# A change to a kernel

A Trainium2 kernel in raw Bass. Each change is traced through the code before it is run; then its result is given, and at the end why.

## The inputs

From the reference program:

~~~python
D_MODEL = 2048
BATCH = 1
SEQ = 256
DEPTH = 1
GMLP_WIDTH = 1024
GMLP_GROUPS = 8
GMLP_GROUP_DIM = GMLP_WIDTH // GMLP_GROUPS
CHUNK = 128
ATTN_HEADS = 8
HEAD_DIM = 128
ATTN_WIDTH = ATTN_HEADS * HEAD_DIM
Q_LORA_RANK = 512
IDX_HEADS = 16
IDX_HEAD_DIM = 64
IDX_ROPE_DIM = 32
INDEX_TOPK = 256
QUERY_BLOCK = 128
ROPE_THETA = 10000.0
FFN_HIDDEN = -(-8 * D_MODEL // (3 * 256)) * 256
N_MOD = 6
NORM_EPS = 1e-6
COL_UV = 0
COL_QLAT = COL_UV + 2 * GMLP_WIDTH
COL_K = COL_QLAT + Q_LORA_RANK
COL_V = COL_K + ATTN_WIDTH
COL_KIDX = COL_V + ATTN_WIDTH
COL_IDXW = COL_KIDX + IDX_HEAD_DIM
COL_GATE = COL_IDXW + IDX_HEADS
IN_COLS = COL_GATE + 2 * D_MODEL
DEPTH_2 = 2
N_A_LAYERS = DEPTH_2 // 2
N_B_LAYERS = DEPTH_2 - N_A_LAYERS
RMS_EPS = 1e-6
E_A = D_MODEL
POOL_WINDOWS = (2, 4, 8, 16)
N_POOL_GROUPS = len(POOL_WINDOWS)
POOL_GROUP_DIM = E_A // N_POOL_GROUPS
HEADS_PER_GROUP = D_MODEL // HEAD_DIM
DILATED_PAIRS = ((128, 1), (512, 4), (2048, 16))
NEG_INF = -1e30
def setup_inputs(seed=0):
    out = dict(first_inputs(seed))
    for name, value in second_inputs(seed + 1).items():
        if name != "x":
            out[name + "_2"] = value
    return out
def setup_inputs(seed=0):
    import zlib
    import numpy as np
    out = dict(_drawn_inputs(seed))
    spreads = {}
    factors = {'gmlp_ln_b': 8.0, 'kidx_ln_b': 5.438, 'norm_kv_2': 3.58, 'norm_b_2': 3.432}
    for name, (base, spread) in spreads.items():
        noise = np.random.default_rng([zlib.crc32(name.encode()), seed]).standard_normal(out[name].shape)
        drawn = base * np.exp(spread * noise) if base else spread * noise
        out[name] = __import__('jax').numpy.asarray(drawn.astype(out[name].dtype))
    for name, factor in factors.items():
        out[name] = (out[name] * factor).astype(out[name].dtype)
    return out
~~~

## The kernel

This version passes the check below. Parts that the changes do not touch are left out, as marked.

~~~python
from contextlib import ExitStack, contextmanager
import numpy as np
import concourse.bass as bass
from concourse import mybir
F32 = mybir.dt.float32
F32R = mybir.dt.float32r
BF16 = mybir.dt.bfloat16
ALU = mybir.AluOpType
ACT = mybir.ActivationFunctionType
AX_X = mybir.AxisListType.X
P = 128
TT = 2
T = TT * P
D = 2048
KD = D // P
N = 512
UNIT = 1024
RING = 4
# ... lines 19 to 23 left out
FFN = 5632
FT = FFN // N
# ... lines 26 to 28 left out
EPS = 1e-6
# ... lines 30 to 33 left out
START_BLOCKS = 8
LATE_BLOCKS = 16
# ... lines 36 to 41 left out
GATE_M, SCALE_F, SHIFT_F, GATE_F = (4 * (START_BLOCKS + 4 * i) for i in range(4))
A_UNITS = 4 * 19 + 8 + 8 * 8 + 4 * 8 + 4 * 8 + FT * 16 + 4 * (FK // 2) + 4 * 20 + 3 * 32
# ... lines 44 to 52 left out
MERGE0, OUT0, FFN0 = GATES0 + 64, GATES0 + 96, GATES0 + 128
# ... lines 54 to 57 left out
assert HEAD_AT[-1] + 5 < TURN0
FFN_MOD = 5
def spaced(first, units, n):
    return [first + i * units // n for i in range(n)]
LATE = spaced(GATES0 + 20, 44, 44) + spaced(MERGE0, 32, 30) + spaced(OUT0, 24, 22) + spaced(FFN0 + 8, 64, 32)
LATE_WIDE = LATE_BLOCKS // 2
assert len(LATE) == len(set(LATE)) == LATE_WIDE * KD and LATE == sorted(LATE)
START_AT = {q * PHASE + kt: (q + 1, kt) for q in range(QUARTERS - 1) for kt in range(KD)}
START_SLOTS, LATE_SLOTS = 6, 4
RING_LATE = (LATE_WIDE - 2) * KD
assert LATE[RING_LATE - 1] < FFN0 <= LATE[RING_LATE]
MODS = {unit: 1 for unit in LATE[RING_LATE:]}
LATE_SUMS = [LATE[b * KD + KD - 1] + 3 * half for b in range(LATE_WIDE) for half in range(2)]
TAKES = [unit + 5 for unit in LATE_SUMS]
RING_MODS = START_UNITS + RING_LATE
STREAM = RING_MODS + 2 * KD + A_UNITS
# ... lines 74 to 80 stand in the diff
COPIES_BEFORE_K2 = KEYS_COPIED[1] + 8 + HEADS1
class Counts:
    def __init__(self):
        self.n, self.turn, self.steps = {}, None, {}
    def at(self, name, div=1):
        n = self.n.get(name, 0) // div
        step = self.steps.get(name, 0)
        if self.turn is None or not step:
            return n
        assert step % div == 0
        return self.turn * (step // div) + n
    def up(self, name, k=1, div=1):
        self.n[name] = self.n.get(name, 0) + k
        return self.at(name, div)
    def slot(self, name, ring):
        assert self.turn is None or self.steps.get(name, 0) % ring == 0, name
        return self.n.get(name, 0) % ring
    @contextmanager
    def loop(self, engine, turns, **steps):
        first = dict(self.n)
# ... lines 101 to 105 left out
        done = {k: v - first.get(k, 0) for k, v in self.n.items() if v != first.get(k, 0)}
        assert done == steps, (done, steps)
        for k, s in steps.items():
            self.n[k] = first.get(k, 0) + turns * s
def two_blocks(nc, x_in, fm_in, row_in, table_in, mask1_in, mask2_in, pool_in, ws_in, kidx_in,
               wa, wb, wc, out):
    with ExitStack() as ctx:
        def sem(name):
            return ctx.enter_context(nc.semaphore(name))
        top = [nc.sbuf_base + 127 & ~127]
        def sb(name, shape, dt=F32, at=None):
            size = int(np.prod(shape[1:])) * (2 if dt == BF16 else 4)
            if at is None:
                at = top[0] + 31 & ~31
                top[0] = at + size
            return nc.alloc_sbuf_tensor_at(name, shape, dt, offset=at)
        raw = sb("raw", [P, RING, UNIT])
        hi = sb("hi", [P, RING, UNIT], F32R)
        lo = sb("lo", [P, RING, UNIT], F32R)
        x_at = top[0]
        x = sb("x", [P, TT, D])
        tok_at = top[0]
        tok = sb("tok", [P, 2, TT, N])
        junk_x = sb("junk_x", [P, TT, D], BF16, at=tok_at)
        junk = sb("junk", [P, TT, N], BF16)
        ident = sb("ident", [P, P])
        fm = sb("fm", [P, FM_COLS])
        modfm = sb("modfm", [P, 96])
        fA = sb("fA", [P, KD])
        fG = sb("fG", [P, KD])
        ropeC = sb("ropeC", [P, TT, HD])
        ropeS = sb("ropeS", [P, TT, HD])
        iropeC = sb("iropeC", [P, TT, IROPE])
        iropeS = sb("iropeS", [P, TT, IROPE])
        ones = sb("ones", [P, 1])
        ssq = sb("ssq", [P, TT])
        ssqp = sb("ssqp", [P, TT, 4])
# ... lines 143 to 148 stand in the diff
        esum = sb("esum", [P, TT])
        resum = sb("resum", [P, TT])
        best8 = sb("best8", [P, TT, 8])
        sgt = sb("sgt", [P, TT, N])
        h_at = top[0]
        Hh = sb("Hh", [P, KD, T], F32R)
        Hl = sb("Hl", [P, KD, T], F32R)
        free = top[0]
        KB = 1024
# ... lines 158 to 163 left out
        mergedh = sb("mergedh", [P, KD, T], F32R, at=free)
        mergedl = sb("mergedl", [P, KD, T], F32R, at=free + 16 * KB)
        sg_at = free + 32 * KB
        sg = sb("sg", [P, TT, 2 * D], at=sg_at)
        xn = sb("xn", [P, TT, D], at=sg_at)
# ... lines 169 to 175 left out
        mix = sb("mix", [P, TT, D], at=sg_at)
# ... lines 177 to 179 left out
        gm1 = sb("gm1", [P, D], at=sg_at + 16 * KB)
# ... lines 181 to 228 left out
        acc = ctx.enter_context(nc.psum_tensor("acc", [P, 4, N], F32))
# ... lines 230 to 237 left out
        raw_loaded = [sem(f"raw_loaded{i}") for i in range(RING)]
# ... lines 239 to 243 left out
        unit_split = sem("unit_split")
        hi_ready = sem("hi_ready")
        unit_used = sem("unit_used")
        acc_free = [sem(f"acc_free{i}") for i in range(4)]
# ... lines 248 to 259 left out
        ssq_ready = sem("ssq_ready")
# ... lines 261 to 269 left out
        idx_ready = sem("idx_ready")
        relu_ready = sem("relu_ready")
        relu_read = sem("relu_read")
        s_ready = sem("s_ready")
        att_ready = sem("att_ready")
        exp_ready = sem("exp_ready")
        p_ready = sem("p_ready")
        o_ready = sem("o_ready")
        gmlp_ready = sem("gmlp_ready")
# ... lines 279 to 286 stand in the diff
        def cols(start, n):
            return bass.ds(start, n) if not isinstance(start, int) else slice(start, start + n)
        def vec(name, k, n=1):
            return fm[:, cols(k + FM[name], n)]
        def late_sums(block):
            if block >= LATE_WIDE - 2:
                return (macc_end, macc_tok)[block % 2][:]
            return macc[:, block % 2, :]
        def part_at(part, tt):
# ... lines 296 to 302 left out
        def _(sp):
            sp.dma_start(fm[:], fm_in).then_inc(fm_loaded, 16)
            c = Counts()
            def load(src):
                s = c.slot("unit", RING)
                if c.n.get("unit", 0) >= RING:
                    sp.wait_ge(unit_split, c.at("unit") - (RING - 1))
                sp.dma_start(raw[:, s, 0:src.shape[-1]], src).then_inc(raw_loaded[s], 16)
# ... lines 311 to 315 left out
            def load_late(i):
                if i == 0:
                    sp.wait_ge(unit_used, RING + Q3B + 2)
# ... lines 319 to 348 left out
        def _(pool):
            pool.memset(ones[:], 1.0).then_inc(memory_set, 1)
# ... lines 351 to 355 left out
        def _(act):
            c = Counts()
            def split(units, n_wide=UNIT):
                for _ in range(units):
                    n = 4 * 80 if c.n.get("unit", 0) in NARROW else n_wide
                    c.up("raw", MODS.get(c.n.get("unit", 0), 0))
                    r, s = c.slot("raw", RING), c.slot("unit", RING)
                    act.wait_ge(raw_loaded[r], c.at("raw", RING) * 16 + 16)
                    c.up("raw")
                    act.wait_ge(unit_used, c.at("unit") + 1)
                    act.activation(hi[:, s, 0:n], raw[:, r, 0:n], ACT.Copy).then_inc(hi_ready, 1)
                    c.up("unit")
            def split_to(unit, n=UNIT):
                split(unit - c.n.get("unit", 0), n)
            def tile_done(ahead=RING):
                act.wait_ge(unit_used, c.at("unit") + (RING - ahead))
            def root():
                act.wait_ge(var_ready, c.up("var"))
                act.activation(std[:], var[:], ACT.Sqrt).then_inc(std_ready, 1)
            def take_hi(dst, k, b, gain=None, last=True):
                if gain is None:
                    ins = act.activation(dst[:, cols(k, 2), :], tb[:, b, :].rearrange("p (k t) -> p k t", k=2), ACT.Copy)
                else:
                    for j in range(2):
                        ins = act.activation(dst[:, cols(k + j, 1), :], tb[:, b:b + 1, j * T:(j + 1) * T], ACT.Copy,
                                             scale=gain(j))
# ... lines 382 to 387 left out
            def copy_tile(dst, k):
                for b in range(2):
                    act.wait_ge(tr_copy, c.up("copy"))
                    act.activation(dst[:, cols(k + 2 * b, 2), :], tb[:, b, :].rearrange("p (k t) -> p k t", k=2),
                                   ACT.Copy).then_inc(tb_free[b], 1)
            def read_out(dst_of, pair, func=ACT.Copy, scaled=False):
                for tt in range(TT):
                    ins = act.activation(dst_of(tt), acc[:, 2 * pair + tt, :], func,
                                         scale=rstd[:, tt:tt + 1] if scaled else 1.0)
                    ins.then_inc(acc_free[2 * pair + tt], 1)
            def square_tile(pair, col):
                tile_done(3)
                for tt in range(TT):
                    act.activation(junk[:, tt, :], acc[:, 2 * pair + tt, :], ACT.Square,
                                   accum_out=ssqp[:, tt, cols(col, 1)]).then_inc(evac, 1)
            def spread_rows(dst, banks=(2, 2, 2, 2)):
                for q, b in enumerate(banks):
                    act.wait_ge(row_ready, c.up("row"))
                    act.activation(dst[:, q * N:(q + 1) * N], tb[:, b, :], ACT.Copy).then_inc(tb_free[b], 1)
            def square_x():
                for i in range(2):
                    n = slice(i * D // 2, (i + 1) * D // 2)
                    for tt in range(TT):
                        act.wait_ge(x_ready, c.up("x"))
                        ins = act.activation(junk_x[:, tt, n], x[:, tt, n], ACT.Square, accum_out=ssqp[:, tt, i:i + 1])
                ins.then_inc(ssq_ready, 1)
            def finished(unit):
                act.wait_ge(unit_used, RING + unit + 1)
            def put_by(part):
                finished(2 + 2 * part + 1)
                for tt in range(TT):
                    b = 2 * (part % 2) + tt
                    act.activation(part_at(part, tt), acc[:, b, :], ACT.Copy).then_inc(acc_free[b], 1)
            def scale_in(q):
                act.wait_ge(fa_ready, q + 1)
                for k in range(4 * q, 4 * q + 4):
                    shift = 8 * q + 4 + k % 4
                    ins = act.activation(Hh[:, k, :] if q == 0 else xnT[:, k, :], xnT[:, k, :], ACT.Identity,
                                         scale=fA[:, k:k + 1], bias=modfm[:, shift:shift + 1])
# ... lines 427 to 436 left out
            ins.then_inc(ssq_ready, 1)
            root()
            act.wait_ge(rstd_ready, 1)
            for tt in range(TT):
                act.activation(xn[:, tt, :], x[:, tt, :], ACT.Copy, scale=rstd[:, tt:tt + 1]).then_inc(xn_ready, 1)
# ... lines 442 to 472 left out
            ins.then_inc(ssq_ready, 1)
# ... lines 474 to 476 left out
            act.activation(kxT[0:80, :], tb[0:80, 2, 0:T], ACT.Copy).then_inc(tb_free[2], 1)
            split_to(K3B)
            act.wait_ge(tr_copy, c.up("copy"))
            act.activation(kx[:], tb[:, 2, 0:TT * 80].rearrange("p (t n) -> p t n", t=TT), ACT.Copy).then_inc(tb_free[2], 1)
# ... lines 481 to 489 left out
            act.activation(kT2[64:128, 1, :], tb[64:128, 2, 0:T], ACT.Copy).then_inc(tb_free[2], 1)
# ... lines 491 to 501 left out
            for i in range(IH):
# ... lines 503 to 520 left out
                if i == 12:
                    root()
            for upto in range(GATES0 + 10, MERGE0 + 6):
# ... lines 524 to 527 left out
                if since_exp == 0 and 0 <= exp_of < HEADS1:
                    for tt, at in ((0, slice(T, T + P)), (1, slice(0, T))):
                        act.wait_ge(att_ready, c.up("att"))
                        ins = act.activation(att1[:, at], att1[:, at], ACT.Exp, bias=nmax[:, tt:tt + 1],
                                             accum_out=esum[:, tt:tt + 1])
                    ins.then_inc(exp_ready, 1)
                if since_turn == 0 and 0 <= turn_of < HEADS1:
                    act.wait_ge(tr_copy, c.up("copy"))
                    act.activation(pt1[:], tb[:, 1, 0:384], ACT.Copy).then_inc(tb_free[1], 1)
                if 0 <= upto - TURN0 - 4 < 6:
                    act.wait_ge(tr_split, c.up("split"))
                    take_hi(Hh, 2 * (upto - TURN0 - 4), (upto - TURN0) % 2)
                if upto >= MERGE0 + 4:
                    act.wait_ge(tr_split, c.up("split"))
                    take_hi(Hh, 12 + 2 * (upto - MERGE0 - 4), upto % 2)
                if since == 0 and n >= 0:
                    finished(GATES0 + 8 * n + 7)
                    read_out(lambda tt: sg[:, tt, n * N:(n + 1) * N], n % 2, ACT.Sigmoid)
            for j in range(4):
                split_to(MERGE0 + 8 * j + 14)
                take_hi_tile(mergedh, j * 4)
            for q in range(4):
# ... lines 550 to 580 stand in the diff
            spread_rows(gm2, (2, 3, 2, 3))
            for t in range(4):
                split(FK // 2 - 1)
                square_tile(t % 2, t)
                if t < 3:
                    split(1)
            root()
            split(1)
            act.wait_ge(x_ready, c.at("x") + 2 * TT)
            for k in range(KD // 2):
                act.wait_ge(tr_split, c.up("split"))
                take_hi(Hh, 2 * k, k % 4, lambda j: vec("norm_a", 2 * k + j))
            act.dma_start(poolM[:], pool_in).then_inc(pool_loaded, 16)
            act.dma_start(mask2[:], mask2_in).then_inc(mask_loaded, 16)
            square_x()
            root()
            act.wait_ge(rstd_ready, c.at("var"))
            with c.loop(act, 4, unit=20, raw=20, split=4) as g:
                split(8)
                tile_done()
                read_out(lambda tt: u[:, tt, :], 0, scaled=True)
# ... lines 602 to 607 left out
                read_out(lambda tt: sgt[:, tt, :], 1, ACT.Silu, scaled=True)
                split(4)
                take_hi_tile(zh, g * 4, lambda j: vec("scale_a", g * 4 + j))
            c.n["acc0"] = c.n["acc1"] = TILES_BEFORE_OUT_A // 2
            with c.loop(act, 2, unit=16, raw=16, split=4, acc0=1, acc1=1) as i:
                for e in range(2):
                    split(8)
                    n = c.up(f"acc{e}")
                    for tt in range(TT):
                        act.wait_ge(acc_free[2 * e + tt], n + 1)
# ... lines 618 to 627 left out
            act.wait_ge(rstd_ready, c.at("var"))
# ... lines 629 to 636 left out
            def attention(now=W, ahead=W):
# ... lines 638 to 643 left out
                for tt, at in ((1, slice(0, NG * T)), (0, slice(NG * T, NG * (T + P)))):
                    act.wait_ge(att_ready, c.up("att"))
                    ins = act.activation(att2[:, at], att2[:, at], ACT.Exp, bias=nmax[:, tt:tt + 1],
                                         accum_out=esum[:, tt:tt + 1])
# ... lines 648 to 650 left out
                act.activation(pt2[:], tb[:, 3, 0:384], ACT.Copy).then_inc(tb_free[3], 1)
# ... lines 652 to 666 left out
            for i in range(4):
                split(8 if i < 3 else 4)
                n = c.up(f"acc{i % 2}")
                for tt in range(TT):
                    act.wait_ge(acc_free[2 * (i % 2) + tt], n + 1)
# ... lines 672 to 675 left out
        def _(dve):
            c = Counts()
            def chain(ins):
                ins.then_inc(dve_chain, 1)
                dve.wait_ge(dve_chain, c.up("chain"))
            def split(units, n_wide=UNIT):
                for _ in range(units):
                    n = 4 * 80 if c.n.get("unit", 0) in NARROW else n_wide
                    if c.n.get("unit", 0) in TAKES:
                        add_up_block()
                    if c.n.get("unit", 0) in START_AT:
                        start_unit(*START_AT[c.n.get("unit", 0)])
                    if c.n.get("unit", 0) in LATE:
                        late_unit(LATE.index(c.n["unit"]))
                    r, s = c.slot("raw", RING), c.slot("unit", RING)
                    dve.wait_ge(hi_ready, c.up("unit"))
                    dve.tensor_tensor(lo[:, s, 0:n], raw[:, r, 0:n], hi[:, s, 0:n].bitcast(F32), ALU.subtract)\
                        .then_inc(unit_split, 1)
                    c.up("raw")
            def split_to(unit, n=UNIT):
                split(unit - c.n.get("unit", 0), n)
            def tile_done(ahead=RING):
                dve.wait_ge(unit_used, c.at("unit") + (RING - ahead))
            def late_unit(i):
# ... lines 700 to 705 left out
                else:
                    if block < LATE_WIDE - 2:
                        dve.wait_ge(mod_used, START_UNITS + i)
                    else:
                        dve.wait_ge(unit_split, c.n["late"])
# ... lines 711 to 714 left out
                else:
                    s = c.slot("raw", RING)
                    dve.wait_ge(raw_loaded[s], c.at("raw", RING) * 16 + 16)
# ... lines 718 to 724 left out
                else:
                    ins.then_inc(unit_split, 1)
                    c.n["late"] = c.up("raw")
            def add_up_block():
                dve.wait_ge(mod_read, c.at("took") + (QUARTERS + 2 + 1))
                dve.tensor_reduce(modfm[:, cols(c.at("took") * 4 + START_BLOCKS * 4, 4)],
                                  tb[:, 3, :].rearrange("p (q s) -> p q s", q=4), AX_X, ALU.add).then_inc(mod_taken, 1)
                c.up("took")
            def add_bias(start, n):
                dve.wait_ge(mod_taken, c.at("took") + QUARTERS)
                chain(dve.tensor_tensor(modfm[:, start:start + n], modfm[:, start:start + n], vec("b_mod", start, n), ALU.add))
            def gated_gain(gate, gain):
                dve.tensor_tensor(fG[:], modfm[:, gate:gate + KD], vec(gain, 0, KD), ALU.mult).then_inc(gate_ready, 1)
            def inverse_root():
                dve.wait_ge(std_ready, c.up("std"))
                dve.reciprocal(rstd[:], std[:]).then_inc(rstd_ready, 1)
                dve.wait_ge(rstd_ready, c.n["std"])
            def rms(n):
                dve.tensor_scalar(var[:], ssq[:], 1.0 / n, EPS, ALU.mult, ALU.add).then_inc(var_ready, 1)
                inverse_root()
            def sum_squares(parts=4):
                chain(dve.tensor_reduce(ssq[:], ssqp[:, :, 0:parts], AX_X, ALU.add))
# ... lines 747 to 757 left out
            def rotate(pair, dst, heads, dim, half, cos, sin, width=N, src=None):
# ... lines 759 to 761 left out
                for tt in range(TT):
# ... lines 763 to 770 left out
                    if src is None:
                        ins.then_inc(acc_free[2 * pair + tt], 1)
# ... lines 773 to 788 left out
            def take_lo_tile(dst, src_hi, k, gain=None, banks=(0, 1)):
                for i, b in enumerate(banks):
                    dve.wait_ge(tr_hi, c.up("hi"))
# ... lines 792 to 818 left out
            def start_input(q):
                dve.wait_ge(mod_read, 2 + q + 1)
                m, k = q * 8, q * 4
                dve.tensor_tensor(modfm[:, m:m + 8], tb[:, 3, m:m + 8], vec("b_mod", m, 8), ALU.add).then_inc(mod_taken, 1)
                dve.wait_ge(mod_taken, q + 1)
                dve.scalar_tensor_tensor(fA[:, k:k + 4], modfm[:, m:m + 4], 1.0, vec("g_pre_mix", k, 4),
                                         ALU.add, ALU.mult).then_inc(fa_ready, 1)
# ... lines 826 to 837 left out
            for kt in range(KD):
                start_unit(0, kt)
                if kt == 4:
                    dve.wait_ge(ssq_ready, c.up("ssq"))
# ... lines 842 to 846 left out
            def add_part(q, part, pair, last):
                dve.wait_ge(unit_used, RING + last + 1)
                for tt in range(TT):
                    dve.wait_ge(acc_free[2 * (part % 2) + tt], part // 2 + 2)
                    dve.tensor_tensor(part_at(part, tt), acc[:, 2 * pair + tt, :], part_at(part, tt), ALU.add)                        .then_inc(acc_free[2 * pair + tt], 1)
# ... lines 852 to 867 left out
            dve.wait_ge(ssq_ready, c.up("ssq"))
# ... lines 869 to 874 left out
            for tt in range(TT):
                dve.wait_ge(acc_free[tt], (QUARTERS - 1) * PARTS // 2 + 2)
# ... lines 877 to 902 left out
            for tt in range(TT):
                dve.wait_ge(acc_free[tt], (QUARTERS - 1) * PARTS // 2 + 3)
# ... lines 905 to 916 left out
            def add_uv(part):
                last = UV3 + 4 * (part - 4) + 1
                add_part(QUARTERS - 1, part, 1, last)
                dve.wait_ge(acc_free[3], TILES_BEFORE_GATES // 2 - 4 + part - 3 + 1)
                dve.sem_inc(uv_summed, 1)
# ... lines 922 to 926 left out
            for i in range(IH):
# ... lines 928 to 942 left out
                dve.scalar_tensor_tensor(score[:, keys[tt]], rl[:, tt, w:2 * w], weight(1), score[:, keys[tt]],
                                         ALU.mult, ALU.add).then_inc(relu_read, 1)
# ... lines 945 to 1009 left out
            for k in range(6):
                split_to(TURN0 + k + 5)
                dve.wait_ge(tr_hi, c.up("hi"))
                take_lo(Hl, Hh, 2 * k, k % 2)
            def merge_a(j):
                split_to(MERGE0 + 8 * j + 7)
                tile_done(3)
                for tt in range(TT):
                    dve.tensor_tensor(tok[:, j % 2, tt, :], acc[:, tt, :], sg[:, tt, cols(j * N, N)], ALU.mult)\
                        .then_inc(acc_free[tt], 1)
            def merge_b(j):
                split_to(MERGE0 + 8 * j + 11)
                tile_done(3)
                for tt in range(TT):
                    dve.tensor_tensor(sgt[:, tt, :], acc[:, 2 + tt, :], sg[:, tt, cols(j * N + D, N)], ALU.mult)\
                        .then_inc(acc_free[2 + tt], 1)
                for tt in range(TT):
                    dve.wait_ge(acc_free[2 + tt], j + (TILES_BEFORE_MERGE // 2 + 2))
                    ins = dve.tensor_tensor(tok[:, j % 2, tt, :], tok[:, j % 2, tt, :], sgt[:, tt, :], ALU.add)
                ins.then_inc(tok_ready, 1)
                split_to(MERGE0 + 8 * j + 14)
                take_lo_tile(mergedl, mergedh, j * 4)
            for k in range(2):
                split_to(MERGE0 + k + 5)
                dve.wait_ge(tr_hi, c.up("hi"))
                take_lo(Hl, Hh, 12 + 2 * k, k)
            add_bias(GATE_M, KD)
# ... lines 1037 to 1040 left out
            def gated_tile(dst, gains, pair, col):
                for tt in range(TT):
                    dve.wait_ge(evac, c.up("evac"))
                    dve.tensor_tensor(dst[:, tt, cols(col, N)], acc[:, 2 * pair + tt, :], gains[:, cols(col, N)], ALU.mult)\
                        .then_inc(acc_free[2 * pair + tt], 1)
            def add_normed(src):
                sum_squares()
                rms(D)
                for n in (slice(0, D // 2), slice(D // 2, D)):
# ... lines 1050 to 1070 stand in the diff
                    kt = 2 * k + j
                    ins = dve.tensor_scalar(sgt[:, k % 2, j * T:(j + 1) * T], tb[:, k % 4, j * T:(j + 1) * T], fA[:, kt:kt + 1],
                                            modfm[:, SHIFT_F + kt:SHIFT_F + kt + 1], ALU.mult, ALU.add)
# ... lines 1074 to 1086 stand in the diff
            with c.loop(dve, FT - FFN_MOD, unit=16, raw=16, hi=2) as n:
                hidden(n + FFN_MOD)
            split(FK // 2 - 1)
            for t in range(4):
                gated_tile(fmix, gm2, t % 2, t * N)
                if t < 3:
                    split(FK // 2)
            add_normed(fmix)
            split(1)
            for k in range(KD // 2):
                dve.wait_ge(tr_hi, c.up("hi"))
                take_lo(Hl, Hh, 2 * k, k % 4, lambda j: vec("norm_a", 2 * k + j))
            dve.wait_ge(ssq_ready, c.up("ssq"))
            sum_squares(2)
            rms(D)
            with c.loop(dve, 4, unit=20, raw=20, hi=4) as g:
# ... lines 1103 to 1110 left out
                take_lo_tile(zl, zh, g * 4, lambda j: vec("scale_a", g * 4 + j))
            with c.loop(dve, 2, unit=16, raw=16, hi=4) as i:
                for e in range(2):
# ... lines 1114 to 1116 left out
                    for tt in range(TT):
                        dve.tensor_tensor(tok[:, e, tt, :], acc[:, 2 * e + tt, :], x[:, tt, cols(t * N, N)], ALU.add)\
                            .then_inc(acc_free[2 * e + tt], 1)
                    for b in range(2):
                        k = t * 4 + 2 * b
                        dve.wait_ge(tr_hi, c.up("hi"))
# ... lines 1123 to 1181 left out
            for i in range(4):
# ... lines 1183 to 1186 left out
                for tt in range(TT):
                    dve.wait_ge(acc_free[2 * (i % 2) + tt], (TILES_BEFORE_OUT_B - 4 + i) // 2 + 2)
# ... lines 1189 to 1191 left out
            for i in range(4):
                split(8 if i < 3 else 4)
                tile_done(RING if i < 3 else 0)
                for tt in range(TT):
                    xt = x[:, tt, i * N:(i + 1) * N]
                    dve.tensor_tensor(xt, acc[:, 2 * (i % 2) + tt, :], xt, ALU.add).then_inc(acc_free[2 * (i % 2) + tt], 1)
# ... lines 1198 to 1201 left out
            for tt in range(TT):
                for q in range(4):
                    xt = x[:, tt, q * N:(q + 1) * N]
                    dve.scalar_tensor_tensor(xt, xt, rstd[:, tt:tt + 1], tb[:, q, :], ALU.mult, ALU.mult).then_inc(out_ready, 1)
        @block.tensor
        def _(pe):
            c = Counts()
            pe.sem_inc(unit_used, RING)
            pe.sem_inc(mod_read, 2)
            for b in range(4):
                pe.sem_inc(acc_free[b], 1)
                pe.sem_inc(tb_free[b], 1)
            def products(dst, h, l, k, s, kts, n, first, last):
                for i in range(kts):
                    for tt in range(TT):
                        a, b = h[:, k + i, tt * P:(tt + 1) * P], l[:, k + i, tt * P:(tt + 1) * P]
                        w = slice(i * n, (i + 1) * n)
                        pe.matmul(dst(tt), a, hi[:, s, w], start=first and i == 0, stop=False)
                        pe.matmul(dst(tt), a, lo[:, s, w], start=False, stop=False)
                        mm = pe.matmul(dst(tt), b, hi[:, s, w], start=False, stop=last and i == kts - 1)
                mm.then_inc(unit_used, 1)
            def open_tile(pair, n=N):
                for tt in range(TT):
                    pe.wait_ge(acc_free[2 * pair + tt], c.at(f"acc{pair}") + 1)
                c.up(f"acc{pair}")
                return lambda tt: acc[:, 2 * pair + tt, 0:n]
            def unit(dst, h, l, k, kts, n, first, last):
                s, u = c.slot("unit", RING), c.n.get("unit", 0)
                c.up("raw", 1 + MODS.get(u, 0))
                c.up("unit")
                pe.wait_ge(unit_split, c.at("raw"))
                products(dst, h, l, k, s, kts, n, first, last)
                if u in LATE_SUMS:
                    late_sum(LATE_SUMS.index(u))
            def tile(h, l, pair, units, n=N, kts=2, k=0, dst=None, before={}, after={}):
                if dst is None:
                    dst = open_tile(pair, n)
                for i in range(units):
                    if i in before:
                        before[i]()
# ... lines 1242 to 1247 stand in the diff
            def taken(*banks):
                for b in banks:
                    pe.wait_ge(tb_free[b], c.at(f"tb{b}") + 1)
            def fill(b):
                taken(b)
                c.up(f"tb{b}")
            def transpose_pair(src, b, done):
                fill(b)
# ... lines 1256 to 1262 left out
            def transpose_tok(slot, done):
                transpose_tile(lambda tt: tok[:, slot, tt, :], done)
            def turned(slot, done=tr_copy):
                pe.wait_ge(tok_ready, c.up("tok"))
                transpose_tok(slot, done)
            def late_sum(block):
                if block == 0:
                    pe.wait_ge(relu_ready, IH)
                if block // 2 < LATE_WIDE - 2:
# ... lines 1272 to 1296 left out
            pe.wait_ge(xn_ready, TT)
# ... lines 1298 to 1302 left out
            def index_unit(q):
# ... lines 1304 to 1306 left out
                pe.wait_ge(unit_split, c.at("raw"))
                for i in range(4):
# ... lines 1309 to 1312 left out
                    mm = pe.matmul(tb[0:80, 2, 0:T], hi[:, s, w], Hl[:, k, :], start=False, stop=last)
                mm.then_inc(unit_used, 1)
# ... lines 1315 to 1422 left out
            def turn_y(k):
# ... lines 1424 to 1430 left out
                split_y.append((tb_free[k % 2], c.at(f"tb{k % 2}") + 1))
            for n in range(HEADS1):
                tile(Hh, Hl, n % 2, 8, after={i: (lambda u=GATES0 + 8 * n + i: after_gate(u)) for i in range(8)})
# ... lines 1434 to 1439 left out
                ins.then_inc(row_ready, 1)
            def when_split(units):
                return {j: (lambda j=j: pe.wait_ge(*units[j])) for j in range(len(units))}
            split_now = lambda: taken(0, 1)
            tile(Hh, Hl, 0, 4, before=when_split(split_y[0:4]), after={0: lambda: turn_y(6), 1: lambda: turn_y(7)})
            tile(Hh, Hl, 1, 4, k=8, before=when_split(split_y[4:8]))
            for j in range(1, 4):
                tile(Hh, Hl, 0, 4, after={2: lambda: turned((j - 1) % 2, tr_split)})
# ... lines 1448 to 1469 stand in the diff
            with c.loop(pe, FT - FFN_MOD, unit=16, raw=16, acc0=1, acc1=1, tb0=1, tb1=1):
                next_hidden()
            def last_hidden():
                read_out(1)
                transpose_tok(0, tr_split)
                pe.wait_ge(gate_ready, 2)
                spread(lambda j: fG[:, j:j + 1], lambda q: 2 + q % 2)
            for t in range(4):
                if t == 0:
                    tile(hidh, hidl, 0, FK // 2, before={FK // 2 - 2: split_now}, after={1: last_hidden})
                else:
                    tile(hidh, hidl, t % 2, FK // 2)
            pe.wait_ge(mod_taken, c.at("late") + QUARTERS)
# ... lines 1483 to 1489 stand in the diff
                def pooled():
                    pe.wait_ge(pool_loaded, 16)
                    read_out(0)
                    for b in range(2):
                        fill(2 + b)
                        for j in range(2):
                            us = lambda s: u[:, s, (2 * b + j) * P:(2 * b + j + 1) * P]
                            m = lambda at, n: poolM[:, cols(g, 1), at:at + n].rearrange("p a t -> p (a t)")
# ... lines 1498 to 1504 left out
                tile(Hh, Hl, 0, 8, before=before, after=after)
                tile(Hh, Hl, 1, 8, after={1: pooled})
                tile(ph, pl, None, 4, kts=1, dst=lambda tt: tb[:, 2 + tt, :], before={0: group_banks})
# ... lines 1508 to 1510 left out
            pooling_group(0, before=when_split(split_by))
            with c.loop(pe, 3, unit=20, raw=20, acc0=1, acc1=1, tb0=1, tb1=1, tb2=2, tb3=2) as g:
                pooling_group(g + 1, after={1: last_group})
            with c.loop(pe, 2, unit=16, raw=16, acc0=1, acc1=1, tb0=2, tb1=2):
                for e in range(2):
                    def last_tile():
                        taken(2, 3)
                        read_out(1 - e)
                        transpose_tok(1 - e, tr_split)
                    tile(zh, zl, e, 8, before={6: split_now}, after={1: last_tile})
            def last_out():
                read_out(1)
# ... lines 1523 to 1599 left out
def _layout(a):
# ... lines 1601 to 1644 left out
    stream, at, first = [wmod[0:RING_MODS], wa[0:min(MODS)]], RING_MODS, min(MODS)
    for unit in sorted(MODS):
        stream += [wa[first:unit], wmod[at:at + 1]]
        at, first = at + 1, unit
# ... lines 1649 to 1657 left out
def kernel(**inputs):
# ... lines 1659 to 1662 left out
    for name, v in zip(_INS, _layout({k: np.asarray(v) for k, v in inputs.items()})):
        arrays[f"in_{name}_dram"] = v
        args.append(nc.dram_tensor(f"in_{name}_dram", v.shape, mybir.dt.from_np(v.dtype), kind="ExternalInput").ap())
# ... lines 1666 to 1669 left out
~~~

## The check

Each version is built for the chip and then run in the instruction-level simulator with its race detector on. The run must end, and the outputs must be finite and agree with the reference within bounds. A version can fail by a data race, a semaphore race, a deadlock, NaN or inf, wrong values, a read of memory that it has not written, or a refusal by the build. The simulator fills memory that was never written with NaN and refuses most reads of bytes that still belong to an earlier tile.

## Change 1, to the kernel above

~~~diff
--- before.py
+++ after.py
@@ -74,7 +74,8 @@
 NARROW = [q * PHASE + PHASE - 1 for q in range(QUARTERS - 1)] + [KIDX3]
 TILES_BEFORE_GATES = (QUARTERS - 1) * PARTS + 12
 TILES_BEFORE_MERGE = TILES_BEFORE_GATES + 8
-TILES_BEFORE_OUT_A = TILES_BEFORE_MERGE + 8 + 4 + 2 * FT + 4 + 8
+TILES_BEFORE_OUT = TILES_BEFORE_MERGE + 8
+TILES_BEFORE_OUT_A = TILES_BEFORE_OUT + 4 + 2 * FT + 4 + 8
 TILES_BEFORE_OUT_B = TILES_BEFORE_OUT_A + 4 + 8 + HEADS2 + 4
 KX_COPIED = KD // 2 + 1
 KEYS_COPIED = KX_COPIED + 2, KX_COPIED + 2 + 1 + 2
@@ -143,6 +144,7 @@
         var = sb("var", [P, TT])
         std = sb("std", [P, TT])
         rstd = sb("rstd", [P, TT])
+        rstd2 = sb("rstd2", [P, TT])
         stats = sb("stats", [P, TT, 2, 6])
         mv = sb("mv", [P, TT, 2])
         nmax = sb("nmax", [P, TT])
@@ -279,8 +281,15 @@
         v_normed = sem("v_normed")
         y_ready = sem("y_ready")
         x_ready = sem("x_ready")
+        x2_ready = sem("x2_ready")
+        xs_ready = sem("xs_ready")
         xn_ready = sem("xn_ready")
         fa_ready = sem("fa_ready")
+        half_done = sem("half_done")
+        half_squared = sem("half_squared")
+        half_std = sem("half_std")
+        half_rstd = sem("half_rstd")
+        base_ready = sem("base_ready")
         out_ready = sem("out_ready")
         dve_chain = sem("dve_chain")
         stored = sem("stored")
@@ -550,31 +559,70 @@
                 split_to(OUT0 + 7 + q)
                 act.wait_ge(row_ready, c.up("row"))
                 act.activation(gm1[:, q * N:(q + 1) * N], tb[:, 2, :], ACT.Copy).then_inc(tb_free[2], 1)
-            for t in range(4):
+            for t in range(3):
                 split_to(OUT0 + 8 * t + 11)
                 square_tile(t % 2, t)
+                if t == 0:
+                    act.activation(best8[:, 0, 0:1], ones[:], ACT.Sqrt)
                 if t == 1:
                     split_to(OUT0 + 25)
                     act.wait_ge(mod_used, START_UNITS + RING_LATE)
                     act.dma_start(x[:], x_in).then_inc(x_loaded, 16)
-            root()
-            split(1)
-            square_x()
-            root()
-            for k in range(KD // 2):
+            split_to(FFN0)
+            def half_root(tt, base):
+                act.wait_ge(half_squared, c.at("squared"))
+                act.wait_ge(base_ready, base)
+                act.activation(std[:, tt:tt + 1], ssqp[:, tt, 3:4], ACT.Sqrt, scale=1.0 / D, bias=var[:, tt:tt + 1])\
+                    .then_inc(half_std, 1)
+            def chunk(i):
+                return slice(i * N, (i + 1) * N)
+            for tt in range(TT):
+                if tt == 0:
+                    act.wait_ge(half_done, c.up("half"))
+                else:
+                    finished(FFN0 - 1)
+                act.activation(junk[:, tt, :], acc[:, 2 + tt, :], ACT.Square, accum_out=ssqp[:, tt, 3:4]).then_inc(half_squared, 1)
+                c.up("squared")
+                half_root(tt, 1)
+                split(1)
+                for i in range(4):
+                    act.wait_ge(x2_ready, c.up("x2"))
+                    act.activation(junk_x[:, tt, chunk(i)], x[:, tt, chunk(i)], ACT.Square, accum_out=ssqp[:, tt, i:i + 1])\
+                        .then_inc(half_squared, 1)
+                    c.up("squared")
+                half_root(tt, tt + 2)
+                if tt == 0:
+                    split(1)
+            def take_scaled(k):
                 act.wait_ge(tr_split, c.up("split"))
                 for j in range(2):
                     ins = act.activation(Hh[:, 2 * k + j, :], tb[:, k % 4, j * T:(j + 1) * T], ACT.Identity,
                                          scale=fA[:, 2 * k + j:2 * k + j + 1],
                                          bias=modfm[:, SHIFT_F + 2 * k + j:SHIFT_F + 2 * k + j + 1])
                 ins.then_inc(tr_hi, 1)
-            def hidden(n):
-                split(8)
+            def scale_x(i):
+                for tt in range(TT):
+                    ins = act.activation(mix[:, tt, chunk(i)], x[:, tt, chunk(i)], ACT.Copy, scale=rstd2[:, tt:tt + 1])
+                ins.then_inc(xs_ready, 1)
+            for k in range(3):
+                take_scaled(k)
+            act.wait_ge(half_rstd, 2 * TT)
+            scale_x(2)
+            split(1)
+            take_scaled(3)
+            split(1)
+            scale_x(3)
+            for k in range(4, KD // 2):
+                take_scaled(k)
+                split(1)
+            def hidden(n, first=8):
+                split(first)
                 tile_done()
                 read_out(lambda tt: sgt[:, tt, :], 0, ACT.Silu)
                 split(8)
                 take_hi_tile(hidh, n * 4)
-            for n in range(FFN_MOD):
+            hidden(0, FFN0 + 12 - c.n["unit"])
+            for n in range(1, FFN_MOD):
                 hidden(n)
             with c.loop(act, FT - FFN_MOD, unit=16, raw=16, split=2) as n:
                 hidden(n + FFN_MOD)
@@ -1050,21 +1098,39 @@
                     for tt in range(TT):
                         dve.scalar_tensor_tensor(x[:, tt, n], src[:, tt, n], rstd[:, tt:tt + 1], x[:, tt, n], ALU.mult, ALU.add)\
                             .then_inc(x_ready, 1)
-            for t in range(4):
+            for t in range(3):
                 split_to(OUT0 + 8 * t + 11)
-                if t == 3:
-                    add_bias(SCALE_F, 2 * KD)
-                    dve.scalar_tensor_tensor(fA[:], modfm[:, SCALE_F:SCALE_F + KD], 1.0, vec("g_pre_ffn", 0, KD), ALU.add, ALU.mult)
                 gated_tile(mix, gm1, t % 2, t * N)
+            split_to(FFN0)
+            add_bias(SCALE_F, 2 * KD)
+            dve.scalar_tensor_tensor(fA[:], modfm[:, SCALE_F:SCALE_F + KD], 1.0, vec("g_pre_ffn", 0, KD), ALU.add, ALU.mult)
+            chain(dve.tensor_reduce(ssq[:], ssqp[:, :, 0:3], AX_X, ALU.add))
+            dve.tensor_scalar(var[:], ssq[:], 1.0 / D, EPS, ALU.mult, ALU.add).then_inc(base_ready, 1)
             dve.wait_ge(x_loaded, 2 * 16)
-            add_normed(mix)
-            split(1)
-            dve.wait_ge(ssq_ready, c.up("ssq"))
-            sum_squares(2)
-            rms(D)
-            for n in (slice(0, D // 2), slice(D // 2, D)):
-                for tt in range(TT):
-                    dve.tensor_scalar(mix[:, tt, n], x[:, tt, n], rstd[:, tt:tt + 1], None, ALU.mult).then_inc(xn_ready, 1)
+            def half_inverse(dst, tt):
+                dve.wait_ge(half_std, c.up("half_std"))
+                dve.reciprocal(dst[:, tt:tt + 1], std[:, tt:tt + 1]).then_inc(half_rstd, 1)
+                dve.wait_ge(half_rstd, c.n["half_std"])
+            def chunk(i):
+                return slice(i * N, (i + 1) * N)
+            for tt in range(TT):
+                dve.wait_ge(half_squared, c.up("squared"))
+                dve.tensor_tensor(mix[:, tt, 3 * N:], acc[:, 2 + tt, :], gm1[:, 3 * N:], ALU.mult).then_inc(acc_free[2 + tt], 1)
+                half_inverse(rstd, tt)
+                dve.wait_ge(acc_free[2 + tt], TILES_BEFORE_OUT // 2 + 3)
+                for i in range(4):
+                    dve.scalar_tensor_tensor(x[:, tt, chunk(i)], mix[:, tt, chunk(i)], rstd[:, tt:tt + 1], x[:, tt, chunk(i)],
+                                             ALU.mult, ALU.add).then_inc(x2_ready, 1)
+                if tt == 0:
+                    split(1)
+                dve.wait_ge(half_squared, c.up("squared", 3))
+                chain(dve.tensor_reduce(ssq[:, tt:tt + 1], ssqp[:, tt, 0:3], AX_X, ALU.add))
+                dve.tensor_scalar(var[:, tt:tt + 1], ssq[:, tt:tt + 1], 1.0 / D, EPS, ALU.mult, ALU.add).then_inc(base_ready, 1)
+                c.up("squared")
+                half_inverse(rstd2, tt)
+                for i in range(2):
+                    dve.tensor_scalar(mix[:, tt, chunk(i)], x[:, tt, chunk(i)], rstd2[:, tt:tt + 1], None, ALU.mult)\
+                        .then_inc(xn_ready, 1)
             for k in range(KD // 2):
                 dve.wait_ge(tr_hi, c.up("hi"))
                 for j in range(2):
@@ -1074,13 +1140,15 @@
                 chain(ins)
                 dve.tensor_tensor(Hl[:, 2 * k:2 * k + 2, :], sgt[:, k % 2, :].rearrange("p (k t) -> p k t", k=2),
                                   Hh[:, 2 * k:2 * k + 2, :].bitcast(F32), ALU.subtract).then_inc(tb_free[k % 4], 1)
-            def hidden(n):
-                split(16)
+                split(1)
+            def hidden(n, units=16):
+                split(units)
                 tile_done()
                 for tt in range(TT):
                     dve.tensor_tensor(tok[:, 0, tt, :], acc[:, 2 + tt, :], sgt[:, tt, :], ALU.mult).then_inc(acc_free[2 + tt], 1)
                 take_lo_tile(hidl, hidh, n * 4)
-            for n in range(FFN_MOD):
+            hidden(0, FFN0 + 20 - c.n["unit"])
+            for n in range(1, FFN_MOD):
                 hidden(n)
             add_bias(GATE_F, KD)
             gated_gain(GATE_F, "g_post_ffn")
@@ -1242,6 +1310,28 @@
                     unit(dst, h, l, k + kts * i, kts, n, i == 0, i == units - 1)
                     if i in after:
                         after[i]()
+            def tile_by_halves(h, l, pair, units):
+                dst = open_tile(pair)
+                for i in range(units - RING):
+                    unit(dst, h, l, 2 * i, 2, N, i == 0, False)
+                held = []
+                for i in range(units - RING, units):
+                    held.append((i, c.slot("unit", RING), c.up("raw")))
+                    c.up("unit")
+                for tt in range(TT):
+                    for i, s, split in held:
+                        if tt == 0:
+                            pe.wait_ge(unit_split, split)
+                        for j in range(2):
+                            a, b = h[:, 2 * i + j, tt * P:(tt + 1) * P], l[:, 2 * i + j, tt * P:(tt + 1) * P]
+                            w = slice(j * N, (j + 1) * N)
+                            pe.matmul(dst(tt), a, hi[:, s, w], start=False, stop=False)
+                            pe.matmul(dst(tt), a, lo[:, s, w], start=False, stop=False)
+                            mm = pe.matmul(dst(tt), b, hi[:, s, w], start=False, stop=i == units - 1 and j == 1)
+                        if tt == TT - 1:
+                            mm.then_inc(unit_used, 1)
+                    if tt == 0:
+                        mm.then_inc(half_done, 1)
             def read_out(pair):
                 for tt in range(TT):
                     pe.wait_ge(acc_free[2 * pair + tt], c.at(f"acc{pair}") + 1)
@@ -1448,22 +1538,34 @@
                 tile(Hh, Hl, 1, 4, k=8)
             hooks = {q + 3: (lambda q=q: spread_gate_m(q)) for q in range(4)}
             hooks[2] = lambda: turned(1, tr_split)
-            for t in range(4):
+            for t in range(3):
                 tile(mergedh, mergedl, t % 2, 8, before={6: split_now} if t == 0 else {}, after=hooks if t == 0 else {})
+            assert LATE_SUMS[2 * (LATE_WIDE - 2) - 1] < FFN0 - RING
+            tile_by_halves(mergedh, mergedl, 1, 8)
+            def keep_warm(bank, n, h, l):
+                for _ in range(n):
+                    pe.matmul(acc[:, bank, :], h[:, 0, 0:P], l[:, 0:2, :].rearrange("p k t -> p (k t)"), start=True, stop=True)
+            read_out(0)
+            keep_warm(0, 20, mergedh, mergedl)
             pe.wait_ge(mod_taken, c.at("late") + QUARTERS)
             split_by = []
-            for k in range(KD // 2):
-                if k % 4 == 0:
-                    pe.wait_ge(xn_ready, TT + TT * (k // 4 + 1))
+            def turn_x(k):
+                if k < 4:
+                    pe.wait_ge(xn_ready, TT + (3 if k < 2 else 4))
+                else:
+                    pe.wait_ge(xs_ready, 1 if k < 6 else 2)
                 transpose_pair(lambda tt, j: mix[:, tt, (2 * k + j) * P:(2 * k + j + 1) * P], k % 4, tr_split)
                 split_by.append((tb_free[k % 4], c.at(f"tb{k % 4}") + 1))
+            for k in range(3):
+                turn_x(k)
             def next_hidden():
                 def hidden():
                     read_out(1)
                     transpose_tok(0, tr_split)
                 tile(Hh, Hl, 0, 8, after={1: hidden})
                 tile(Hh, Hl, 1, 8)
-            tile(Hh, Hl, 0, 8, before=when_split(split_by))
+            tile(Hh, Hl, 0, 8, before={k: (lambda k=k: pe.wait_ge(*split_by[k])) for k in range(KD // 2)},
+                 after={k: (lambda k=k: turn_x(k + 3)) for k in range(KD // 2 - 3)})
             tile(Hh, Hl, 1, 8)
             for n in range(FFN_MOD - 1):
                 next_hidden()
@@ -1483,7 +1585,7 @@
             split_by = []
             for k in range(KD // 2):
                 if k % 4 == 0:
-                    pe.wait_ge(x_ready, 2 * TT + TT * (k // 4 + 1))
+                    pe.wait_ge(x_ready, TT * (k // 4 + 1))
                 transpose_pair(lambda tt, j: x[:, tt, (2 * k + j) * P:(2 * k + j + 1) * P], k % 4, tr_split)
                 split_by.append((tb_free[k % 4], c.at(f"tb{k % 4}") + 1))
             def pooling_group(g, before={}, after={}):
~~~

### Trace

1. Hunks in order.
 - Constants: `TILES_BEFORE_OUT` is split out; `TILES_BEFORE_OUT_A` is rewritten.
 - SBUF: `rstd2` [P,2] is added.
 - Semaphores: `x2_ready`, `xs_ready`, `half_done`, `half_squared`, `half_std`, `half_rstd` and `base_ready` are added.
 - ACT: three squared tiles, a stray Sqrt into `best8`, then a per-`tt` tail on acc banks 2 and 3, `scale_x`, `take_scaled` mixed with `split(1)`, and a shorter first `hidden`.
 - DVE: the matching half-wise tail, one split per `Hl` step, `hidden(0, ...)`.
 - PE: `tile_by_halves`, 20 `keep_warm` matmuls into acc bank 0, `turn_x` mixed into the first FFN tile, and a smaller `x_ready` constant.

2. Constants. `TILES_BEFORE_OUT_A` expands to `TILES_BEFORE_MERGE + 8 + 4 + 2*FT + 4 + 8`, as before. DVE waits `acc_free[2 + tt], TILES_BEFORE_OUT // 2 + 3`. The bank starts at 1, gains `TILES_BEFORE_OUT // 2`, then one each for t=1 and t=3: the sum equals the wait. It is met by DVE's own `mix[:, tt, 3 * N:]` write, which closes that same-engine read-after-write.

3. `tile_by_halves`, 8 units at OUT0+24..31, pair 1. Units 24..27 go through `unit(..., i == 0, False)`. Units 28..31 are held in four distinct slots. Could ACT overwrite a held slot between the passes? ACT's split of FFN0 waits `unit_used` >= FFN0+1, with `unit_used` preloaded by 4, so OUT0+28 must have signalled. That signal is on the `tt == TT - 1` matmul only. Closed.
 Could a late unit or late sum fall among the held ones? The last ring late unit is OUT0+21*24//22 = OUT0+22; its second sum is at OUT0+25, below OUT0+28, and `MODS` starts at FFN0+8. So plain `c.up("raw")` agrees with `unit`, and the assert holds.

4. Banks. `half_done` is on the last matmul into bank 2; ACT then squares bank 2 while PE writes bank 3. The Trainium skill says different banks do not collide. DVE multiplies bank 2 only after `half_squared`, so ACT and DVE do not overlap there. Bank 3 waits `finished(FFN0 - 1)`, that is `unit_used` >= RING+FFN0, on the last matmul of all.

5. `half_squared`. ACT produces 1 (tile square, tt0), 2..5 (x chunks), 6, 7..10. DVE waits 1, then `c.up("squared", 3)` = 4, then bumps to 5; tt1 waits 6, then 9. At 4 columns 0..2 of `ssqp[:, 0]` are new, exactly what its reduce reads. ACT's own waits before Sqrt are 1, 5, 6, 10, closing the accumulator read-after-write on `ssqp[:, tt, 3:4]`.

6. `base_ready` and `var`. The first increment covers both columns of the old sums; the next two cover one column each. ACT waits 1, 2, 1, 3. May DVE overwrite `var[:, 0]` before the first root reads it? DVE passes `half_std` >= 1 first. May ACT overwrite old `ssqp[:, 0, 0:3]` before DVE reduces it? The chunk squares follow the ACT wait for base 1. The added term is sum(0..2)/D+EPS plus column 3 over D: the full mean square. Closed.

7. `half_std` goes 1..4 in order (rstd 0, rstd2 0, rstd 1, rstd2 1) on both engines, and `half_rstd` follows the same count. DVE waits on its own reciprocal before using it as a scalar operand. The Trainium skill warns that such a back-to-back read is stale without a wait; the wait is printed.

8. `x` and `mix`. DVE stores x chunks and raises `x2_ready` 1..8; ACT waits each. DVE's normalised chunks 0 and 1 follow `half_squared` 4/9 and `half_std`, so the x writes have landed. ACT's `scale_x` of chunks 2 and 3 overwrites `mix` after all eight `x2_ready` and `half_rstd` 4, so DVE has finished reading them. PE waits `xn_ready` 5 for k<2: 2 from ACT's earlier xn, then tt0 c0=3, tt0 c1=4, tt1 c0=5. It waits 6 for k=2,3, and `xs_ready` 1 or 2 for the rest. Each value implies both row tiles.

9. Unit arithmetic. ACT after FFN0: 3 splits in the tail, one before and one after `take_scaled(3)`, four in the last loop, making 9; `hidden(0, 3)` reaches FFN0+12, and `tile_done` then means FFN0+7 is used. Eight more reach FFN0+20. DVE: 1, plus 8, plus 11, also FFN0+20. These match the old totals.

10. Deadlock through the mixed FFN tile? PE turns k=0..2 first. Unit FFN0 needs `Hl` step 0 and DVE's split of FFN0, already done in the tail. `turn_x(3)` follows; ACT takes 3, then splits +4 (unit FFN0 used). Middle trip: unit FFN0+3 needs DVE step 3, which needs only `take_scaled(3)`, and its own split, done after step 2. Then `turn_x(6)` uses `xs_ready` 2, raised before `take_scaled(4)`. Last: unit +4 then `turn_x(7)`, `take_scaled(7)`, ACT split +8, which needs unit +4 used. DVE's split of +8 runs `late_unit(96)` after all `Hl` steps, the same place in DVE order as before. No cycle. Bank reuse: `turn_x(4)` refills tb bank 0 after `taken` sees DVE step 0. The `before` lambda reads `split_by[k]` only when called, after `turn_x(k)` appended it.

11. Late modulation: the last ring take is at OUT0+30, within `split_to(FFN0)`. `SCALE_F` is 48, `2 * KD` reaches column 80, and twelve taken blocks fill 32..80. `add_bias` is therefore not early. `fA` and `modfm` precede `base_ready`, which ACT has waited on.

12. `keep_warm`: `read_out(0)` waits for tile t=2 to be freed on banks 0 and 1. Operands are F32R, 128 columns by 512, one bank. The following tile restarts the bank with `start`; PE matmuls complete in order. `mergedh` cannot be replaced early: any visible later writer of the FFN hidden buffers depends on transposes behind these matmuls.

13. Removed waits. Two `root()` go with two `rms`; `square_x` goes with one `ssq` wait; `x_ready` loses four increments, ACT's `c.at("x") + 2 * TT` becomes 4 and PE's constant drops by `2 * TT`. Two `evac` go on each side. Later uses in omitted lines cannot be checked.

14. The stray Sqrt writes one column of `best8` from `ones`. Omitted lines hold the uses of `best8` and who orders `memory_set` before ACT. ACT at OUT0+11 has long been behind PE and DVE through `unit_used`, and its next `evac` increment orders later DVE work. `rstd2` costs at most 32 bytes.

15. Weighing: no fault was found on the printed lines. The riskiest new access is ACT refilling the held ring slots; `if tt == TT - 1: mm.then_inc(unit_used, 1)` closes it. The residual risk is the `best8` write and unseen users of the shifted counters. Forecast: it passes.

Verdict before the run: it passes the check (chance of passing: 85 in 100).

### Result

The version passed the check.

## Why change 1 passed

A near version failed with a data race:

~~~text
PsumBankConflict: PSUM bank conflict (core 0): Activation READ(acc) and the earlier DVE READ(acc) both use PSUM bank 2, partitions 0-31, and nothing orders them: the earlier instruction is DVE instruction #725 and engine Activation is only synchronized with DVE instructions through #720.
Prior Instruction I-5616 : DVE TensorTensor wait:S[half_done]>=1 out=[dt.float32@mix_98_set+1536:[[4096, 128], [1, 512]]] in=[dt.float32@acc_set+1024:[[2048, 128], [1, 512]], dt.float32@gm1_101_set+1536:[[2048, 128], [1, 512]]] op=AluOpType.mult  update:S[dve_chain]++1
[cut]
~~~

From that version to this one (the hunks that bear on the fault; 3 others are left out):

~~~diff
--- before.py
+++ after.py
@@ -75,5 +75,6 @@
 TILES_BEFORE_GATES = (QUARTERS - 1) * PARTS + 12
 TILES_BEFORE_MERGE = TILES_BEFORE_GATES + 8
-TILES_BEFORE_OUT_A = TILES_BEFORE_MERGE + 8 + 4 + 2 * FT + 4 + 8
+TILES_BEFORE_OUT = TILES_BEFORE_MERGE + 8
+TILES_BEFORE_OUT_A = TILES_BEFORE_OUT + 4 + 2 * FT + 4 + 8
 TILES_BEFORE_OUT_B = TILES_BEFORE_OUT_A + 4 + 8 + HEADS2 + 4
 KX_COPIED = KD // 2 + 1
@@ -1116,11 +1115,8 @@
                 return slice(i * N, (i + 1) * N)
             for tt in range(TT):
-                if tt == 0:
-                    dve.wait_ge(half_done, c.up("half"))
-                else:
-                    dve.wait_ge(unit_used, RING + FFN0)
-                chain(dve.tensor_tensor(mix[:, tt, 3 * N:], acc[:, 2 + tt, :], gm1[:, 3 * N:], ALU.mult))
+                dve.wait_ge(half_squared, c.up("squared"))
+                dve.tensor_tensor(mix[:, tt, 3 * N:], acc[:, 2 + tt, :], gm1[:, 3 * N:], ALU.mult).then_inc(acc_free[2 + tt], 1)
                 half_inverse(rstd, tt)
-                dve.sem_inc(acc_free[2 + tt], 1)
+                dve.wait_ge(acc_free[2 + tt], TILES_BEFORE_OUT // 2 + 3)
                 for i in range(4):
                     dve.scalar_tensor_tensor(x[:, tt, chunk(i)], mix[:, tt, chunk(i)], rstd[:, tt:tt + 1], x[:, tt, chunk(i)],
@@ -1128,5 +1124,5 @@
                 if tt == 0:
                     split(1)
-                dve.wait_ge(half_squared, c.up("squared", 4))
+                dve.wait_ge(half_squared, c.up("squared", 3))
                 chain(dve.tensor_reduce(ssq[:, tt:tt + 1], ssqp[:, tt, 0:3], AX_X, ALU.add))
                 dve.tensor_scalar(var[:, tt:tt + 1], ssq[:, tt:tt + 1], 1.0 / D, EPS, ALU.mult, ALU.add).then_inc(base_ready, 1)
~~~

The easiest place to break is PSUM bank 2 in the tail. Once `half_done` rises, Activation squares `acc[:, 2 + tt, :]` and DVE multiplies the same bank by `gm1`. Both are only reads, but the Trainium skill says two engines on one bank and quadrant at once raise a collision, ScalarE read against VectorE read included.

The change has DVE run `dve.wait_ge(half_squared, c.up("squared"))`, a count raised by the square itself: 1 for tt 0, 6 for tt 1. The square has therefore finished with the bank before the multiply reads it.

In the near version DVE waited only for the PE, through `half_done` or `unit_used`. Its message shows I-5616, at `acc_set+1024`, with `wait:S[half_done]>=1` and `S[dve_chain]++1`, and Activation ordered only through DVE #720 while the conflicting read is #725. The Activation instruction is cut; it is likely the Square on bank 2. Bank 3 had the same gap there (not run).

Two more edits fit the new order. The multiply now raises `acc_free` on completion and DVE waits `TILES_BEFORE_OUT // 2 + 3` for its own write. `c.up("squared", 3)` replaces 4, so the waits still come to 4 and 9.

On a chip. No chip run of this version is shown, and a pass in the simulator leaves that open.

The trace in hindsight. The forecast was right. Step 4 decided it: bank 2 is multiplied "only after `half_squared`", the ordering whose absence failed the near version. Step 5's counts recompute as 1, 4, 6, 9 for DVE and 1, 5, 6, 10 for ACT. Steps 3, 9 and 10 recount correctly too. The closing step named the held ring slots as riskiest, while the near fault lay in the bank 2 reads of step 4. Steps 12, 13 and 14 leaned on left-out lines: later writers of the hidden buffers, later counter users and the uses of `best8`. The pass settles those for this run only.

To carry over. When a change lets two engines each read a PSUM bank after the same PE signal, check that one read is ordered after the other, for example by a wait on a semaphore raised by the other's read, since the Trainium skill counts reads against reads as a collision.
